# A change to a kernel

A Trainium2 kernel in Tile for eight cores. Each change is traced through the code before it is run; then its result is given, and at the end why.

## The inputs

From the reference program:

~~~python
D_MODEL = 1024
BATCH = 1
SEQ = 1024
DEPTH = 1
CHUNK = 64
HEAD_DIM = 64
RWKV_WIDTH = D_MODEL // 2
RWKV_HEADS = RWKV_WIDTH // HEAD_DIM
SC_WIDTH = D_MODEL // 4
SC_KERNEL = 3
CF_WIDTH = D_MODEL // 4
CF_KERNEL = 31
MIX_WIDTH = RWKV_WIDTH + SC_WIDTH + CF_WIDTH
IN_WIDTH = 3 * RWKV_WIDTH + 3 * SC_WIDTH + 2 * CF_WIDTH
DECAY_RANK = 64
ICLR_RANK = 64
GATE_RANK = 128
FFN_HIDDEN = ((8 * D_MODEL + 3 * 256 - 1) // (3 * 256)) * 256
NORM_EPS = 1e-6
LN_EPS = 1e-5
GN_EPS = 64e-5
kernel_name = "hymba_rwkv7_shortconv_conformer_trunk"
_drawn_inputs = setup_float32
def setup_float32(seed: int = 0) -> dict:
    key = jax.random.key(0)
    ks = iter(jax.random.split(key, 40))
    nrm = lambda shape, s: jax.random.normal(next(ks), shape, jnp.float32) * s
    unif = lambda shape: jax.random.uniform(next(ks), shape, jnp.float32)
    L = DEPTH
    return {
        "x": nrm((BATCH, SEQ, D_MODEL), 1.0),
        "w_in": nrm((L, D_MODEL, IN_WIDTH), D_MODEL ** -0.5),
        "mu_rkv": unif((L, 3 * RWKV_WIDTH)),
        "mu_wag": unif((L, 3, D_MODEL)),
        "w0": nrm((L, RWKV_WIDTH), 0.5),
        "w1": nrm((L, D_MODEL, DECAY_RANK), D_MODEL ** -0.5),
        "w2": nrm((L, DECAY_RANK, RWKV_WIDTH), 0.5 * DECAY_RANK ** -0.5),
        "a0": nrm((L, RWKV_WIDTH), 0.5),
        "a1": nrm((L, D_MODEL, ICLR_RANK), D_MODEL ** -0.5),
        "a2": nrm((L, ICLR_RANK, RWKV_WIDTH), 0.5 * ICLR_RANK ** -0.5),
        "g1": nrm((L, D_MODEL, GATE_RANK), D_MODEL ** -0.5),
        "g2": nrm((L, GATE_RANK, RWKV_WIDTH), GATE_RANK ** -0.5),
        "k_k": 0.85 + nrm((L, RWKV_WIDTH), 0.05),
        "k_a": 1.0 + nrm((L, RWKV_WIDTH), 0.05),
        "r_k": nrm((L, RWKV_HEADS, HEAD_DIM), 0.1),
        "lnx_g": 1.0 + nrm((L, RWKV_WIDTH), 0.05),
        "lnx_b": nrm((L, RWKV_WIDTH), 0.01),
        "sc_conv_w": nrm((L, SC_KERNEL, SC_WIDTH), SC_KERNEL ** -0.5),
        "cf_conv_w": nrm((L, CF_KERNEL, CF_WIDTH), CF_KERNEL ** -0.5),
        "cf_conv_b": nrm((L, CF_WIDTH), 0.01),
        "cf_ln_g": 1.0 + nrm((L, CF_WIDTH), 0.05),
        "cf_ln_b": nrm((L, CF_WIDTH), 0.01),
        "w_o": nrm((L, MIX_WIDTH, D_MODEL), MIX_WIDTH ** -0.5),
        "w_gate": nrm((L, D_MODEL, FFN_HIDDEN), D_MODEL ** -0.5),
        "w_up": nrm((L, D_MODEL, FFN_HIDDEN), D_MODEL ** -0.5),
        "w_down": nrm((L, FFN_HIDDEN, D_MODEL), FFN_HIDDEN ** -0.5),
        "pre_mix_g": 1.0 + nrm((L, D_MODEL), 0.05),
        "post_mix_g": 1.0 + nrm((L, D_MODEL), 0.05),
        "pre_ffn_g": 1.0 + nrm((L, D_MODEL), 0.05),
        "post_ffn_g": 1.0 + nrm((L, D_MODEL), 0.05),
    }
def setup_float32(seed=0):
    import zlib
    import numpy as np
    out = dict(_drawn_inputs(seed))
    spreads = {}
    factors = {'k_k': 64.0,
     'lnx_b': 21.553,
     'cf_conv_b': 7.924,
     'cf_ln_g': 2.705,
     'cf_ln_b': 22.234,
     'w1': 3.142,
     'w2': 3.128,
     'k_a': 3.255,
     'lnx_g': 4.107}
    for name, (base, spread) in spreads.items():
        noise = np.random.default_rng([zlib.crc32(name.encode()), seed]).standard_normal(out[name].shape)
        drawn = base * np.exp(spread * noise) if base else spread * noise
        out[name] = __import__('jax').numpy.asarray(drawn.astype(out[name].dtype))
    for name, factor in factors.items():
        out[name] = (out[name] * factor).astype(out[name].dtype)
    return out
def setup_inputs():
    return {k: jnp.asarray(v).astype(jnp.bfloat16) for k, v in setup_float32(0).items()}
~~~

## The kernel

This version passes the check below. Parts that the changes do not touch are left out, as marked.

~~~python
import numpy as np
import ml_dtypes
from concourse import mybir
from concourse.libnrt import PhysicalAddress, get_dma_mask_from_physical
from concourse.libnrt_rust import logical_to_physical_core_id
import concourse.bass as bass
AF = mybir.ActivationFunctionType
ALU = mybir.AluOpType
BF = mybir.dt.bfloat16
F32 = mybir.dt.float32
AX = mybir.AxisListType
G8 = [list(range(8))]
C8 = ("core_a", "core_b", "hbm")
def input_shard_spec():
    return {
        "w0": (None, C8),
        "a0": (None, C8),
        "k_k": (None, C8),
        "k_a": (None, C8),
        "lnx_g": (None, C8),
        "lnx_b": (None, C8),
        "r_k": (None, C8, None),
# ... lines 23 to 26 left out
def const_table():
    s = np.arange(128)[:, None]
    t = np.arange(128)[None, :]
    cols = {}
    cols["idn"] = (s == t)
    lo = (s <= 63).astype(np.float32)
    cols["tin"] = -((s <= t).astype(np.float32) - lo)
# ... lines 34 to 53 left out
    for k, v in cols.items():
        v = np.broadcast_to(np.asarray(v, dtype=np.float32), (128, np.asarray(v).shape[1]))
        off[k] = (o, o + v.shape[1])
        o += v.shape[1]
        out.append(v)
    return np.concatenate(out, axis=1).astype(ml_dtypes.bfloat16), off
def kernel(tc, ins, outs):
    nc = tc.nc
    V, S, PE, PL, SP = nc.vector, nc.scalar, nc.tensor, nc.gpsimd, nc.sync
    pid = SP.partition_id()
    tab, off = const_table()
    tab_d = nc.inline_tensor(tab, name="ctab")
# ... lines 66 to 69 left out
    pers = tc.alloc_tile_pool(name="pers", bufs=1)
    rw = tc.alloc_tile_pool(name="rw", bufs=1)
    early = tc.alloc_tile_pool(name="early", bufs=1, side="right")
    conv = tc.alloc_tile_pool(name="conv", bufs=1, side="right")
    ps = tc.alloc_tile_pool(name="ps", bufs=6, space=bass.MemoryType.PSUM)
    ps2 = tc.alloc_tile_pool(name="ps2", bufs=2, space=bass.MemoryType.PSUM)
    def T(pool, shape, dt, name, **k):
        return pool.tile(shape, dt, name=name, **k)
    def bank(name):
        return ps.tile([128, 512], F32, name=name, tag="b")
    def bank2(name):
        return ps2.tile([128, 512], F32, name=name, tag="cp")
    def bank2b(name):
        return ps2.tile([128, 1024], BF, name=name, tag="cp")
    def bankb(name):
        return ps.tile([128, 1024], BF, name=name, tag="b")
    ct = T(pers, [128, tab.shape[1]], BF, "ct")
    def cst(n):
        a, b = off[n]
        return ct[:, a:b]
    ww, wa = T(early, [128, 8, 64], BF, "ww"), T(early, [128, 8, 64], BF, "wa")
    wg1 = T(early, [128, 8, 128], BF, "wg1")
    pTb = T(pers, [128, 32], BF, "pTb")
    S.dma_start(out=ct[:, 0:642], in_=tab_d[:, 0:642])
    S.dma_start(out=pTb[:, 24:32], in_=ins["pre_mix_g"][0].rearrange("(p a) -> p a", a=8))
    S.preload_act_table_set("natural_log_exp_and_others")
    xo = T(pers, [128, 1024], BF, "xo")
    xh = T(early, [32, 1024], BF, "xh")
    xl = T(early, [128, 8], BF, "xl")
    SP.dma_start(out=xo[:], in_=x[bass.ds(pid * 128, 128), :])
    SP.dma_start(out=xl[:], in_=x[bass.ds(((pid + 7) % 8) * 128 + 127, 1), :].rearrange("o (p a) -> p (o a)", a=8))
    SP.dma_start(out=wg1[:], in_=ins["g1"][0].rearrange("(p a) n -> p a n", a=8))
    flag = T(early, [128, 1], F32, "flag")
    SP.dma_start(out=flag[:], in_=flag_d[bass.ds(pid, 1), :].to_broadcast([128, 1]))
    SP.dma_start(out=pTb[:, 0:24].rearrange("p (q a) -> p q a", q=3), in_=ins["mu_wag"][0].rearrange("q (p a) -> p q a", a=8))
    SP.dma_start(out=wa[:], in_=ins["a1"][0].rearrange("(p a) n -> p a n", a=8))
    SP.dma_start(out=ww[:], in_=ins["w1"][0].rearrange("(p a) n -> p a n", a=8))
    r1 = T(early, [128, 128], BF, "r1")
    zt = T(early, [128, 512], BF, "zt")
    V.memset(zt[:], 0.0)
    V.memset(r1[:], 0.0)
    r2 = T(early, [16, 128], BF, "r2")
    V.memset(r2[:], 0.0)
    wz2 = T(pers, [128, 64], BF, "wz2")
    wa2 = T(pers, [128, 64], BF, "wa2")
    w0z = T(pers, [128, 64], BF, "w0z")
    wg2 = T(pers, [128, 64], BF, "wg2")
    V.memset(wz2[:], 0.0)
    V.memset(wa2[:], 0.0)
    V.memset(w0z[:], 0.0)
    wrkv = T(early, [128, 8, 192], BF, "wrkv")
    for i in (1, 2, 0):
        SP.dma_start(out=wrkv[:, :, i * 64:(i + 1) * 64],
                     in_=w_in[:, bass.ds(pid * 64 + 512 * i, 64)].rearrange("(p a) n -> p a n", a=8))
    SP.dma_start(out=wz2[0:64, :], in_=ins["w2"][0])
    SP.dma_start(out=wa2[64:128, :], in_=ins["a2"][0])
    SP.dma_start(out=w0z[0:1, :], in_=ins["w0"][0].unsqueeze(0))
    SP.dma_start(out=wg2[:], in_=ins["g2"][0])
    SP.dma_start(out=r2[0:3, 0:64], in_=ins["mu_rkv"][0].rearrange("(q c) -> q c", q=3)[:, bass.ds(pid * 64, 64)])
    SP.dma_start(out=xh[:], in_=x[bass.ds(((pid + 7) % 8) * 128 + 96, 32), :])
    PL.dma_start(out=r1[32:40, :], in_=ins["pre_ffn_g"][0].rearrange("(a p) -> a p", p=128))
    PL.dma_start(out=r1[40:46, :], in_=ins["sc_conv_w"][0].rearrange("k (a p) -> (k a) p", p=128))
    PL.dma_start(out=r1[46:108, :], in_=ins["cf_conv_w"][0].rearrange("k (a p) -> (k a) p", p=128))
    PL.dma_start(out=r1[108:110, :], in_=ins["cf_conv_b"][0].rearrange("(a p) -> a p", p=128))
    PL.dma_start(out=r1[110:112, :], in_=ins["cf_ln_g"][0].rearrange("(a p) -> a p", p=128))
    PL.dma_start(out=r1[112:114, :], in_=ins["cf_ln_b"][0].rearrange("(a p) -> a p", p=128))
    def load_r2():
        l_ = []
        for j, n in enumerate(("w0", "a0", "k_k", "k_a", "r_k", "lnx_g", "lnx_b")):
            src = ins[n][0] if n == "r_k" else ins[n][0].unsqueeze(0)
            l_.append(PL.dma_start(out=r2[3 + j:4 + j, 0:64], in_=src))
        return l_
    wsc = T(conv, [128, 8, 1280], BF, "wsc")
    wo = T(pers, [128, 8, 1024], BF, "wo")
    gpo = T(pers, [128, 1024], BF, "gpo")
    gpf = T(pers, [128, 1024], BF, "gpf")
    def load_wo():
        l_ = [SP.dma_start(out=wo[:, b, :],
                           in_=ins["w_o"][0][0:512, :].rearrange("(R b p) n -> b R p n", b=4, p=16)[b]) for b in range(4)]
        l_ += [SP.dma_start(out=wo[:, 4 + 2 * b:6 + 2 * b, :],
                            in_=ins["w_o"][0][512 + 256 * b:768 + 256 * b, :].rearrange("(a p) n -> p a n", p=128))
               for b in range(2)]
        l_.append(SP.dma_start(out=gpo[:], in_=ins["post_mix_g"][0].partition_broadcast(128)))
        l_.append(SP.dma_start(out=gpf[:], in_=ins["post_ffn_g"][0].partition_broadcast(128)))
        return l_
    def load_wsc(i):
        return SP.dma_start(out=wsc[:, :, i * 256:(i + 1) * 256],
                            in_=w_in[:, 1536 + i * 256:1536 + (i + 1) * 256].rearrange("(p a) n -> p a n", a=8))
    OG = [(1, 2, 0, 512), (1, 2, 512, 1024), (4, 6, 0, 512), (2, 4, 0, 256), (6, 8, 0, 256), (4, 6, 512, 1024),
          (2, 4, 256, 640), (6, 8, 256, 640), (2, 4, 640, 1024), (6, 8, 640, 1024)]
    HB = [(i * 512, min(2816, (i + 1) * 512)) for i in range(6)]
    def const1(v, name):
        t_ = T(pers, [128, 1], F32, name)
        V.memset(t_[:], v)
        return t_[:]
    eps_rms = const1(1e-6, "eps_rms")
    eps_ln = const1(1e-5, "eps_ln")
    eps_gn = const1(64e-5, "eps_gn")
    mhalf = const1(-0.5, "mhalf")
    idn = cst("idn")
    pT = T(pers, [128, 128], F32, "pT")
    def sigmoid(dst, src, shape, name, bias=0.0, pool=rw, scale=-1.0):
        e_ = T(pool, shape, F32, name + "_e")
        S.activation(out=e_[:], in_=src, func=AF.Exp, scale=scale, bias=bias)
        S.activation(out=e_[:], in_=e_[:], func=AF.Ln, bias=1.0)
        S.activation(out=dst, in_=e_[:], func=AF.Exp, scale=-1.0)
# ... lines 176 to 191 left out
    wg11 = T(early, [128, 8, 128], BF, "wg11")
    muf = T(early, [128, 24], F32, "muf")
    gf = T(early, [128, 8], F32, "gf")
    rkv = [T(rw, [128, 4, 128], BF, n) for n in ("r_eo", "k_eo", "v_eo")]
    lsend = T(early, [128, 2, 128], BF, "lsend")
    lall = T(rw, [128, 8, 2, 128], BF, "lall")
    tw = T(early, [64, 128], F32, "tw")
    msend = T(rw, [64, 8, 128], BF, "msend")
    p2 = T(rw, [128, 16], F32, "p2")
    p3 = T(rw, [128, 8], F32, "p3")
    ET = mybir.EngineType
    def after(d_, name):
        tc.add_manual_dep(d_.ins, name, mybir.DependencyInfo(mybir.DependencyClass.Sync, mybir.DependencyReason.DATA))
    hb = [bank("tro%d" % n) for n in range(2)]
    xb = bank("xb")
    wb = bank("wb")
    dgh = T(early, [32, 32], BF, "dgh")
    gT = pTb[:, 24:32]
    xo3 = xo[:].rearrange("p (q a) -> p a q", a=8)
    xh3 = xh[:].rearrange("p (q a) -> p a q", a=8)
    man = tc.manual_schedule(engines={ET.PE, ET.DVE, ET.Activation})
    man.__enter__()
    V.memset(hs[:, :, 0:2], 0.0)
    def heat(n):
        for _ in range(n):
            PE.matmul(wb[:], lhsT=zt[:, 0:128], rhs=zt[:], start=True, stop=True)
    heat(10)
    V.tensor_copy(out=gf[:], in_=gT)
    V.tensor_copy(out=muf[:], in_=pTb[:, 0:24])
    S.activation(out=junk[:, 0:512], in_=xo[:, 0:512], func=AF.Square, accum_out=sso[:, 0:1])
    V.scalar_tensor_tensor(out=jv[:], in0=xo[:, 512:1024], scalar=1.0, in1=xo[:, 512:1024], op0=ALU.mult, op1=ALU.mult,
                           accum_out=ssd[:, 0:1])
    V.tensor_tensor(out=sso[:, 0:1], in0=sso[:, 0:1], in1=ssd[:, 0:1], op=ALU.add)
    S.activation(out=rso[:, 0:1], in_=sso[:, 0:1], func=AF.Ln, scale=1.0 / 1024, bias=eps_rms)
    S.activation(out=rso[:, 0:1], in_=rso[:, 0:1], func=AF.Exp, scale=-0.5)
    PL.tensor_tensor(out=wg11[:, 0:6], in0=wg1[:, 0:6], in1=pTb[:, 16:22].unsqueeze(2).to_broadcast([128, 6, 128]), op=ALU.mult)
    V.scalar_tensor_tensor(out=gl[:], in0=xl[:], scalar=1.0, in1=xl[:], op0=ALU.mult, op1=ALU.mult, accum_out=sl_[:])
    V.tensor_copy(out=sl2[:], in_=sl_[:])
    PE.matmul(xb[:, 0:1], lhsT=cst("one"), rhs=sl2[:], start=True, stop=True)
    S.activation(out=rl[:], in_=xb[:, 0:1], func=AF.Ln, scale=1.0 / 1024, bias=eps_rms)
    S.activation(out=rl[:], in_=rl[:], func=AF.Exp, scale=-0.5)
    for a in (6, 7):
        S.activation(out=wg11[:, a, :], in_=wg1[:, a, :], func=AF.Copy, scale=muf[:, 16 + a:17 + a])
    V.tensor_scalar(out=dgo[:], in0=idn, scalar1=rso[:, 0:1], scalar2=None, op0=ALU.mult)
    heat(2)
    for a in range(8):
        PE.matmul(hb[a // 4][:, (a % 4) * 128:(a % 4 + 1) * 128], lhsT=xo3[:, a, :], rhs=dgo[:], start=True, stop=True)
    V.scalar_tensor_tensor(out=gl[:], in0=xl[:], scalar=flag[:], in1=gT, op0=ALU.mult, op1=ALU.mult)
    V.tensor_scalar(out=hs[:, :, 1:2], in0=gl[:].unsqueeze(2), scalar1=rl[:], scalar2=None, op0=ALU.mult)
    for n, (a0_, a1_) in enumerate(((0, 2), (4, 6), (6, 8))):
        V.tensor_tensor(out=hs[:, a0_:a1_, 2:130],
                        in0=hb[a0_ // 4][:, (a0_ % 4) * 128:(a0_ % 4 + 2) * 128].rearrange("p (a t) -> p a t", a=2),
                        in1=gT[:, a0_:a1_].unsqueeze(2).to_broadcast([128, 2, 128]), op=ALU.mult)
    for a in (2, 3):
        S.activation(out=hs[:, a, 2:130], in_=hb[0][:, a * 128:(a + 1) * 128], func=AF.Copy, scale=gf[:, a:a + 1])
    coll = tc.collective(replica_groups=G8, shared_outs=[h_[:] for h_ in hg] + [lall[:]], sems=5)
    cc = coll.__enter__()
    def send(c):
        inc = cc.remote_dma_broadcast_einops(hg[c][:].rearrange("p r a t -> p r (a t)"),
                                             hs[:, 2 * c:2 * c + 2, :].rearrange("p a t -> p (a t)"),
                                             remote_sem=cc.sems[c], repeat="R p c -> S p R c")
        cc.wait_inc(cc.sems[c], inc, acquire=[hg[c][:]])
    for c in range(3):
        send(c)
    trig_h = cc.last_trigger.ins.name
    for d_ in load_r2():
        tc.add_manual_dep(d_.ins, trig_h, mybir.DependencyInfo(mybir.DependencyClass.NoSync, mybir.DependencyReason.DATA))
    pjb = {}
    def proj_mm(q, h, c):
        if c == 0:
            pjb[q, h] = bank("pj%d%d" % (q, h))
        b_ = pjb[q, h]
        for a_ in range(2):
            a = 2 * c + a_
            for p in range(2):
                rhs = hg[c][:].rearrange("p (h i q) a t -> p h q i a t", h=2, q=2)[:, h, p, :, a_, 1:130]
                PE.matmul(b_[p * 64:(p + 1) * 64, 0:258].rearrange("p (c t) -> p c t", t=129),
                          lhsT=wrkv[:, a, q * 64:(q + 1) * 64], rhs=rhs, start=(a == 0), stop=(a == 7))
    def proj_ev(q, h):
        pm = rw.tile([128, 2, 129], BF, name="pm", tag="pm", bufs=2)
        src = pjb[q, h][:, 0:258].rearrange("p (c t) -> p c t", t=129)
        V.tensor_scalar(out=pm[:], in0=src, scalar1=mu_q[q], scalar2=None, op0=ALU.mult)
        V.scalar_tensor_tensor(out=rkv[q][:, 2 * h:2 * h + 2, :], in0=src[:, :, 1:129], scalar=omu[q],
                               in1=pm[:, :, 0:128], op0=ALU.mult, op1=ALU.add)
    r_, k_, v_ = [t_[:].rearrange("p i t -> p (i t)") for t_ in rkv]
    def EO(name, dt=BF):
        t_ = T(rw, [128, 512], dt, name)
        return t_
    def eo3(t_):
        return t_.rearrange("p (i t) -> p i t", i=4)
    def lora2(rhs_j, w_, name, mk):
        b2 = mk(name)
        for p in range(2):
            PE.matmul(b2[p * 64:(p + 1) * 64, :].rearrange("p (i t) -> p i t", i=4), lhsT=w_[:],
                      rhs=lall[:, :, rhs_j, :].rearrange("p (i q) t -> p q i t", q=2)[:, p], start=True, stop=True)
        return b2
    def to_tok(src3, name):
        b2 = bankb("tt" + name)
        for i in range(4):
            PE.transpose(b2[:, i * 128:(i + 1) * 128], src3[:, i, :], idn)
        return b2
    def diag(eng, j):
        return eng.tensor_scalar(out=dg[:, j, :], in0=idn, scalar1=pT[:, 40 + j:41 + j], scalar2=1.0, op0=ALU.mult, op1=ALU.mult)
    sgc_e = T(conv, [128, 2, 160], F32, "sgc_e")
    uc = T(conv, [128, 2, 160], BF, "uc")
# ... lines 297 to 304 left out
    def v3c(b2, n):
        return b2[:, 0:2 * n].rearrange("p (c t) -> p c t", c=2)
    def proj(i, cbs=(0, 1)):
        if 0 in cbs:
            cst_[i] = bank2("sc%d" % i)
        b2 = cst_[i]
        for cb_ in cbs:
            for a in range(8):
                PE.matmul(b2[:, cb_ * 160:(cb_ + 1) * 160], lhsT=wsc[:, a, i * 256 + cb_ * 128:i * 256 + cb_ * 128 + 128],
                          rhs=hTo[:, a, :], start=(a == 0), stop=(a == 7))
        return v3c(b2, 160)
    def conv_a():
        S.activation(out=sgc_e[:], in_=v3c(cst_[4], 160), func=AF.Exp, scale=-1.0)
        S.activation(out=sgc_e[:], in_=sgc_e[:], func=AF.Ln, bias=1.0)
        S.activation(out=sgc_e[:], in_=sgc_e[:], func=AF.Exp, scale=-1.0)
    def conv_b():
        V.tensor_tensor(out=uc[:], in0=v3c(cst_[3], 160), in1=sgc_e[:], op=ALU.mult)
    def conv_c():
        S.copy(out=us[:], in_=proj(2))
    def conv_e():
        V.tensor_tensor(out=us[:], in0=v3c(cst_[1], 160), in1=us[:], op=ALU.mult)
    def conv_g():
        S.copy(out=gbs[:], in_=v3c(cst_[0], 160)[:, :, 32:160])
    def conv_h():
        b2 = bank2("cvs")
        for cb_ in range(2):
            for k in range(3):
                PE.matmul(b2[:, cb_ * 128:(cb_ + 1) * 128], lhsT=dg[:, k * 2 + cb_, :], rhs=us[:, cb_, 30 + k:158 + k],
                          start=(k == 0), stop=(k == 2))
        V.tensor_tensor(out=scT[:], in0=v3c(b2, 128), in1=gbs[:], op=ALU.mult)
    cvl = [(cb_, k) for cb_ in range(2) for k in range(31)]
    def conv_i(n):
        if "cvc" not in cst_:
            cst_["cvc"] = bank2("cvc")
        for _ in range(n):
            if not cvl:
                return
            cb_, k = cvl.pop(0)
            PE.matmul(cst_["cvc"][:, cb_ * 128:(cb_ + 1) * 128], lhsT=dg[:, 6 + k * 2 + cb_, :], rhs=uc[:, cb_, 2 + k:130 + k],
                      start=(k == 0), stop=(k == 30))
    def conv_j():
        for cb_ in range(2):
            S.activation(out=cu[:, cb_, :], in_=cst_["cvc"][:, cb_ * 128:(cb_ + 1) * 128], func=AF.Identity,
                         bias=pT[:, 108 + cb_:109 + cb_])
    def conv_mean(src, name):
        b2 = bank(name)
        for cb_ in range(2):
            PE.matmul(b2[:, 0:128], lhsT=cst("mean"), rhs=src[:, cb_, :], start=(cb_ == 0), stop=(cb_ == 1))
        return b2
    def conv_k(b2):
        V.tensor_tensor(out=xc[:], in0=cu[:], in1=b2[:, 0:128].unsqueeze(1).to_broadcast([128, 2, 128]), op=ALU.subtract)
        S.activation(out=xq[:], in_=xc[:], func=AF.Square)
    def conv_l(b2):
        S.activation(out=rc[:], in_=b2[:, 0:128], func=AF.Ln, bias=eps_ln)
        S.activation(out=rc[:], in_=rc[:], func=AF.Exp, scale=-0.5)
    def conv_m():
        PL.tensor_tensor(out=xc[:], in0=xc[:], in1=rc[:].unsqueeze(1).to_broadcast([128, 2, 128]), op=ALU.mult)
    def conv_n1():
        for cb_ in range(2):
            S.activation(out=xc[:, cb_, :], in_=xc[:, cb_, :], func=AF.Identity, scale=pT[:, 110 + cb_:111 + cb_],
                         bias=pT[:, 112 + cb_:113 + cb_])
    def conv_n2():
        S.activation(out=sl_e[:], in_=xc[:], func=AF.Exp, scale=-1.0)
        S.activation(out=sl_e[:], in_=sl_e[:], func=AF.Ln, bias=1.0)
        S.activation(out=sl_e[:], in_=sl_e[:], func=AF.Exp, scale=-1.0)
    def conv_o():
        V.tensor_tensor(out=cfT[:], in0=xc[:], in1=sl_e[:], op=ALU.mult)
    sq, tk, aE2, Bt, k2, Kt = EO("sq"), EO("tk"), EO("aE2"), EO("Bt"), EO("k2"), EO("Kt")
    E1, E2, E3, aa, gg = EO("E1"), EO("E2"), EO("E3"), EO("aa"), EO("gg")
    ri = EO("ri", F32)
    ze = T(rw, [128, 512], F32, "ze")
    ae = T(rw, [128, 512], F32, "ae")
    xc = ze[:, 0:256].rearrange("p (c t) -> p c t", c=2)
    sl_e = ze[:, 256:512].rearrange("p (c t) -> p c t", c=2)
    sg = T(rw, [128, 8, 64], BF, "sg")
    Dn = T(rw, [128, 4], F32, "Dn")
    AR = T(rw, [128, 4, 256], BF, "AR")
    vt = T(rw, [128, 8, 64], BF, "vt")
    vsum = T(rw, [128, 8], F32, "vsum")
    b1 = bank2b("pr1")
    PE.transpose(b1[:, 0:128], r1[:], idn)
    heat(2)
    V.tensor_tensor(out=dhT[:], in0=hs[:, :, 1:129], in1=hs[:, :, 2:130], op=ALU.subtract)
    V.tensor_tensor(out=ww1[:], in0=ww[:], in1=pTb[:, 0:8].unsqueeze(2).to_broadcast([128, 8, 64]), op=ALU.mult)
    V.tensor_tensor(out=wa1[:], in0=wa[:], in1=pTb[:, 8:16].unsqueeze(2).to_broadcast([128, 8, 64]), op=ALU.mult)
    lh, lg_ps = bank2("lh"), bank("lg")
    for a in range(8):
        PE.matmul(lg_ps[:, 0:128], lhsT=wg1[:, a, :], rhs=hs[:, a, 2:130], start=(a == 0), stop=False)
    for a in range(8):
        PE.matmul(lh[0:64, 0:128], lhsT=ww[:, a, :], rhs=hs[:, a, 2:130], start=(a == 0), stop=False)
        PE.matmul(lh[64:128, 0:128], lhsT=wa[:, a, :], rhs=hs[:, a, 2:130], start=(a == 0), stop=False)
    for a in range(8):
        PE.matmul(lg_ps[:, 0:128], lhsT=wg11[:, a, :], rhs=dhT[:, a, :], start=False, stop=(a == 7))
    for a in range(8):
        PE.matmul(lh[0:64, 0:128], lhsT=ww1[:, a, :], rhs=dhT[:, a, :], start=False, stop=(a == 7))
        PE.matmul(lh[64:128, 0:128], lhsT=wa1[:, a, :], rhs=dhT[:, a, :], start=False, stop=(a == 7))
    V.tensor_copy(out=pT[:], in_=b1[:, 0:128])
    dgl = [j for j in range(68) if j % 2 == 0]
    for j in dgl[:8]:
        diag(V, j)
    sigmoid(tw[:], lh[0:64, 0:128], [64, 128], "tw", pool=early, scale=-2.0)
    sigmoid(lsend[:, 1, :], lg_ps[:, 0:128], [128, 128], "tg", pool=early)
    V.tensor_copy(out=lsend[64:128, 0, :], in_=lh[64:128, 0:128])
    V.tensor_scalar(out=lsend[0:64, 0, :], in0=tw[:], scalar1=2.0, scalar2=-1.0, op0=ALU.mult, op1=ALU.add)
    inc = cc.remote_dma_broadcast_einops(lall[:].rearrange("p r j c -> p r (j c)"),
                                         lsend[:].rearrange("p j c -> p (j c)"),
                                         remote_sem=cc.sems[4], repeat="R p c -> S p R c")
    cc.wait_inc(cc.sems[4], inc, acquire=[lall[:]])
    send(3)
    trig = trig_l = cc.last_trigger.ins.name
    coll.__exit__(None, None, None)
    after(SP.dma_start(out=ct[:, 642:], in_=tab_d[:, 642:]), trig_l)
    for i in (4, 3, 2, 1, 0):
        after(load_wsc(i), trig_l)
    for d_ in load_wo():
        after(d_, trig_l)
    Zfs = {}
    for bs in (16, 32, 64):
        Zfs[bs] = T(rw, [128, 8, 128], BF, "Zf%d" % bs)
        tc.add_manual_dep(PL.memset(Zfs[bs][:], 0.0).ins, trig_l,
                          mybir.DependencyInfo(mybir.DependencyClass.NoSync, mybir.DependencyReason.DATA))
    for j in range(1, 68, 2):
        tc.add_manual_dep(diag(PL, j).ins, trig_l, mybir.DependencyInfo(mybir.DependencyClass.NoSync, mybir.DependencyReason.DATA))
    S.copy(out=hTo[:, :, 32:160], in_=hs[:, :, 2:130])
    V.tensor_copy(out=r2[:, 64:128], in_=r2[:, 0:64])
    for c in range(3):
        for q in (1, 2, 0):
            for h in range(2):
                proj_mm(q, h, c)
    PE.transpose(b1[:, 128:144], r2[:], idn[0:16, 0:16])
    V.tensor_copy(out=p2[:], in_=b1[:, 128:144])
    mu_q = [p2[:, i:i + 1] for i in range(3)]
    a0_, kk_, ka_, rk_, lg_, lb_ = [p2[:, i:i + 1] for i in (4, 5, 6, 7, 8, 9)]
    for i in range(3):
        V.tensor_scalar(out=p3[:, i:i + 1], in0=mu_q[i], scalar1=-1.0, scalar2=1.0, op0=ALU.mult, op1=ALU.add)
    V.tensor_scalar(out=p3[:, 3:4], in0=a0_, scalar1=-1.0, scalar2=None, op0=ALU.mult)
    V.tensor_scalar(out=p3[:, 4:5], in0=kk_, scalar1=-1.0, scalar2=None, op0=ALU.mult)
    V.tensor_scalar(out=p3[:, 5:6], in0=ka_, scalar1=-1.0, scalar2=1.0, op0=ALU.mult, op1=ALU.add)
    omu = [p3[:, i:i + 1] for i in range(3)]
    na0, nkk, omka = p3[:, 3:4], p3[:, 4:5], p3[:, 5:6]
    bh = bank2("trh")
    S.activation(out=junk[0:32, :], in_=xh[:], func=AF.Square, accum_out=sso[0:32, 1:2])
    S.activation(out=rso[0:32, 1:2], in_=sso[0:32, 1:2], func=AF.Ln, scale=1.0 / 1024, bias=eps_rms[0:32])
    S.activation(out=rso[0:32, 1:2], in_=rso[0:32, 1:2], func=AF.Exp, scale=-0.5)
    V.tensor_scalar(out=dgh[:], in0=idn[0:32, 0:32], scalar1=rso[0:32, 1:2], scalar2=flag[0:32], op0=ALU.mult, op1=ALU.mult)
    for a in range(8):
        PE.matmul(bh[:, a * 32:(a + 1) * 32], lhsT=xh3[:, a, :], rhs=dgh[:], start=True, stop=True)
    V.tensor_tensor(out=hTo[:, :, 0:32], in0=bh[:, 0:256].rearrange("p (a t) -> p a t", a=8),
                    in1=gT.unsqueeze(2).to_broadcast([128, 8, 32]), op=ALU.mult)
    zb = bank2("zb")
    for c8 in range(8):
        PE.matmul(zb[:, c8 * 64:(c8 + 1) * 64], lhsT=lall[:, c8, 0, :], rhs=wz2[:], start=True, stop=False)
        PE.matmul(zb[:, c8 * 64:(c8 + 1) * 64], lhsT=cst("one"), rhs=w0z[:], start=False, stop=True)
    S.activation(out=ze[:], in_=zb[:], func=AF.Exp, scale=-1.0)
    S.activation(out=ze[:], in_=ze[:], func=AF.Ln, bias=1.0)
    S.activation(out=sg[:].rearrange("p c j -> p (c j)"), in_=ze[:], func=AF.Exp, scale=-1.0, bias=mhalf)
    ab = lora2(0, wa2, "ab", bank2)
    S.activation(out=ae[:], in_=ab[:], func=AF.Exp, scale=-1.0, bias=na0)
    for j in dgl[8:16]:
        diag(V, j)
    dgl = dgl[16:]
    for q in (1, 2, 0):
        for h in range(2):
            proj_mm(q, h, 3)
    for h in range(2):
        proj_ev(1, h)
    cex = bank("cex")
    for c in range(8):
        p, i = c % 2, c // 2
        PE.matmul(cex[p * 64:(p + 1) * 64, i * 128:(i + 1) * 128], lhsT=sg[:, c, :], rhs=cst("tex"), start=True, stop=True)
    S.activation(out=sq[:], in_=k_, func=AF.Square, scale=kk_)
    S.activation(out=E3[:], in_=cex[:], func=AF.Exp)
    ssk = bank("ssk")
    PE.matmul(ssk[:], lhsT=cst("blk"), rhs=sq[:], start=True, stop=True)
    S.activation(out=ri[:], in_=ssk[:], func=AF.Ln)
    S.activation(out=ri[:], in_=ri[:], func=AF.Exp, scale=-0.5)
# ... lines 481 to 492 left out
    V.scalar_tensor_tensor(out=tk[:], in0=ri[:], scalar=1e12, in1=k_, op0=ALU.min, op1=ALU.mult)
    V.scalar_tensor_tensor(out=AR[:, :, 0:128], in0=eo3(tk[:]), scalar=nkk, in1=eo3(E3[:]), op0=ALU.mult, op1=ALU.mult)
    for h in range(2):
        proj_ev(0, h)
# ... lines 497 to 503 left out
        PE.matmul(o_, lhsT=sg[:, c, :], rhs=hl[:, 1:2], start=(c == 0), stop=True)
    gb = lora2(1, wg2, "gb", bank)
    proj(4)
    V.tensor_tensor(out=aE2[:], in0=aa[:], in1=E2[:], op=ALU.mult)
    V.scalar_tensor_tensor(out=Bt[:], in0=tk[:], scalar=kk_, in1=aE2[:], op0=ALU.mult, op1=ALU.mult)
    V.tensor_tensor(out=AR[:, :, 128:256], in0=eo3(r_), in1=eo3(E1[:]), op=ALU.mult)
    S.activation(out=Dn[:], in_=dnp[:, 0:4], func=AF.Exp)
# ... lines 511 to 515 left out
    AKT = T(rw, [128, 8, 2, 128], BF, "AKT")
# ... lines 517 to 519 left out
    U = T(rw, [128, 8, 128], BF, "U")
# ... lines 521 to 525 left out
    W = T(rw, [128, 8, 128], BF, "W")
    MT = T(rw, [128, 4, 64], BF, "MT")
    ND = T(rw, [128, 4, 64], F32, "ND")
    RW = T(rw, [128, 4, 128], BF, "RW")
# ... lines 530 to 537 left out
    s16 = cst("s16")
    b16 = cst("b16").rearrange("p (b j) -> p b j", j=16).unsqueeze(1)
    suiu = ct[:, off["su"][0]:off["iu"][1]]
    def par4(t_, p, i0=0, i1=4):
        return t_.rearrange("p (i q) t -> p q i t", q=2)[:, p, i0:i1]
    def cb(n, k):
        a = cst(n)
        return a.unsqueeze(1).to_broadcast([128, k, a.shape[1]])
    def level(dst, prods, nm):
        for h in range(2):
            b2 = bank(nm + str(h))
            for i in range(4):
                c = 4 * h + i
                PE.matmul(b2[:, i * 128:(i + 1) * 128], lhsT=prods[0][:, c, :], rhs=prods[1][:, c, :], start=True, stop=True)
            src = b2[:].rearrange("p (i t) -> p i t", i=4)
            V.tensor_copy(out=dst[:, 4 * h:4 * h + 2, :], in_=src[:, 0:2])
            S.copy(out=dst[:, 4 * h + 2:4 * h + 4, :], in_=src[:, 2:4])
    def clevel(dst, l_, src, nm, add):
        b2 = bank(nm)
        for c in range(8):
            o_ = b2[:, c * 16:(c + 1) * 16]
            PE.matmul(o_, lhsT=l_[:, c, :], rhs=s16 if src is None else src[:, c, :], start=True, stop=(add is None))
            if add is not None:
                PE.matmul(o_, lhsT=idn, rhs=s16 if add is True else add[:, c, :], start=False, stop=True)
        S.copy(out=dst[:], in_=b2[:, 0:128].rearrange("p (c j) -> p c j", j=16))
    def fill_g2(p, h):
        rows = slice(p * 64, (p + 1) * 64)
        b2 = bank("g2%d%d" % (p, h))
        for i in range(2):
            PE.matmul(b2[:, i * 256:(i + 1) * 256], lhsT=eo3(Kt[:])[rows, 2 * h + i, :], rhs=AR[rows, 2 * h + i, :], start=True, stop=True)
        o_ = par4(AKT[:].rearrange("p c k t -> p c (k t)"), p, 2 * h, 2 * h + 2)
        S.copy(out=o_, in_=b2[:].rearrange("p (i t) -> p i t", i=2))
        PL.tensor_tensor(out=o_, in0=o_, in1=suiu.unsqueeze(1).to_broadcast([128, 2, 256]), op=ALU.mult)
    def fill_tok(src, dst, name):
        b_ = to_tok(src, name)
        V.tensor_copy(out=dst, in_=b_[:, 0:512].rearrange("p (c j) -> p c j", j=64))
    def mix_part(j0, n, k=4):
        for j in range(j0, j0 + k):
            kb = (4, 5, 6, 7, 0, 1, 2, 3)[j]
            lhs = scT[:, kb - 4, :] if kb in (4, 5) else cfT[:, kb - 6, :] if kb in (6, 7) else mrecv[:, kb, :]
            PE.matmul(mixp[n][:], lhsT=lhs, rhs=wo[:, kb, n * 512:(n + 1) * 512], start=(j == 0), stop=(j == 7))
    def warm(n, name):
        wb = bank(name)
        for _ in range(n):
            PE.matmul(wb[:], lhsT=idn, rhs=ct[:, 0:512], start=True, stop=True)
    conv_a()
    for p in (1, 0):
# ... lines 585 to 590 left out
        V.tensor_tensor(out=par4(D1[:], p), in0=b23, in1=cb("d16", 4), op=ALU.mult)
    for p in range(2):
        rows = slice(p * 64, (p + 1) * 64)
        for h in range(2):
# ... lines 595 to 600 left out
            S.copy(out=o_, in_=b23[:, :, 128:256])
            PL.tensor_tensor(out=o_, in0=o_, in1=cb("iu", 2), op=ALU.mult)
    proj(3)
    proj(2)
    level(D2, (E1m, D1), "d2")
    level(E2m, (D1, E1m), "e2")
    V.tensor_reduce(out=vsum[:], in_=b3, axis=AX.X, op=ALU.add)
    V.tensor_scalar(out=vsum[:], in0=vsum[:], scalar1=1.0 / 64, scalar2=None, op0=ALU.mult)
    V.tensor_tensor(out=vt[:], in0=b3, in1=vsum[:].unsqueeze(2).to_broadcast([128, 8, 64]), op=ALU.subtract)
    conv_b()
    clevel(Ucs[0], D1, None, "uc1", True)
# ... lines 612 to 614 left out
    clevel(Ucs[1], D2, Ucs[0], "uc2", Ucs[0])
    V.tensor_scalar(out=k2[:], in0=aa[:], scalar1=ka_, scalar2=omka, op0=ALU.mult, op1=ALU.add)
    V.tensor_tensor(out=k2[:], in0=k2[:], in1=k_, op=ALU.mult)
    V.tensor_tensor(out=Kt[:], in0=k2[:], in1=E2[:], op=ALU.mult)
    proj(1, (1,))
    conv_e()
    for j in dgl:
        diag(V, j)
    V.scalar_tensor_tensor(out=rk2[:], in0=r_, scalar=rk_, in1=k2[:], op0=ALU.mult, op1=ALU.mult)
    clevel(Ucs[2], D4, Ucs[1], "uc4", Ucs[1])
    proj(0, (0,))
# ... lines 626 to 631 left out
    for h in range(4):
        cs = slice(2 * h, 2 * h + 2)
        (PL if h == 3 else V).tensor_tensor(out=U[:, cs].rearrange("p c (b j) -> p c b j", j=16), in1=b16.to_broadcast([128, 2, 8, 16]),
                                            in0=Ucs[4][:, cs].unsqueeze(2).to_broadcast([128, 2, 8, 16]), op=ALU.mult)
    for bs in (16, 32, 64):
        nb = 64 // bs
# ... lines 638 to 640 left out
        To = Tm[:].rearrange("p c (b q j) -> p c b q j", q=2, j=bs)
        mz = cst("mz%d" % bs).rearrange("p (b j) -> p b j", j=bs).unsqueeze(1).to_broadcast([128, 4, nb, bs])
        for h in range(2):
            cs = slice(4 * h, 4 * h + 4)
# ... lines 645 to 649 left out
        if bs == 16:
            b8 = [bankb("t8%d" % h) for h in range(2)]
            for h in range(2):
                for i in range(4):
                    PE.transpose(b8[h][:, i * 128:(i + 1) * 128], U[:, 4 * h + i, :], idn)
                S.copy(out=Tm[:, 4 * h:4 * h + 4], in_=b8[h][:, 0:512].rearrange("p (c t) -> p c t", c=4))
            conv_h()
            bon = bank("bon")
            PE.matmul(bon[:], lhsT=cst("blk"), rhs=rk2[:], start=True, stop=True)
            V.tensor_tensor(out=BG[:], in0=bon[:], in1=v_, op=ALU.mult)
            V.scalar_tensor_tensor(out=BG[:], in0=BG[:], scalar=lb_, in1=gg[:], op0=ALU.add, op1=ALU.mult)
            V.tensor_scalar(out=G2[:], in0=gg[:], scalar1=lg_, scalar2=None, op0=ALU.mult)
        if bs == 32:
            conv_i(14)
# ... lines 664 to 672 left out
        for h in range(2):
            cs = slice(4 * h, 4 * h + 4)
            b3 = bank("du%d%d" % (bs, h))
            for i in range(4):
                c = 4 * h + i
                o_ = b3[:, i * 64:(i + 1) * 64].rearrange("p (b j) -> p b j", j=bs)
                PE.matmul(o_, lhsT=Tm[:, c, :], rhs=Zv[:, c], start=True, stop=False)
                PE.matmul(o_, lhsT=idn, rhs=Uo[:, c, :, 1, :], start=False, stop=True)
            S.copy(out=Uo[:, cs, :, 1, :], in_=b3[:, 0:256].rearrange("p (c b j) -> p c b j", b=nb, j=bs))
        if bs < 64:
            for h in range(2):
                cs = slice(4 * h, 4 * h + 4)
                b4 = bank("dt%d%d" % (bs, h))
                for i in range(4):
                    c = 4 * h + i
                    o_ = b4[:, i * 64:(i + 1) * 64].rearrange("p (b j) -> p b j", j=bs)
                    PE.matmul(o_, lhsT=Zf[:, c, :], rhs=To[:, c, :, 0, :], start=True, stop=False)
                    PE.matmul(o_, lhsT=idn, rhs=To[:, c, :, 0, :], start=False, stop=True)
                fill_g2(1, h) if bs == 16 else conv_i(4)
                V.tensor_copy(out=To[:, cs, :, 0, :], in_=b4[:, 0:256].rearrange("p (c b j) -> p c b j", b=nb, j=bs))
    fill_tok(eo3(Bt[:]), Btok[:], "b")
# ... lines 694 to 700 left out
        PE.matmul(o_, lhsT=Btok[:, c, :], rhs=W[:, c, 64:128], start=True, stop=False)
        PE.matmul(o_, lhsT=Ktok[:, c, :], rhs=vt[:, c, :], start=False, stop=True)
# ... lines 703 to 712 left out
    gup = tc.alloc_tile_pool(name="gup", bufs=1, side="right", reuse_waits="tile")
    og = [T(gup, [128, r1_ - r0_, c1_ - c0_], BF, "og%d" % n) for n, (r0_, r1_, c0_, c1_) in enumerate(OG)]
    wgt, wup = [None] * 6, [None] * 6
    for i in range(5, -1, -1):
        for nm, lst in (("w_up", wup), ("w_gate", wgt)):
            lst[i] = gup.tile([128, 8, HB[i][1] - HB[i][0]], BF, name="%s%d" % (nm, i))
    def load_gu(i):
        a, b = HB[i]
        return [SP.dma_start(out=lst[i][:], in_=ins[nm][0][:, a:b].rearrange("(a p) n -> p a n", p=128))
                for nm, lst in (("w_gate", wgt), ("w_up", wup))]
    for i in range(3):
        load_gu(i)
    nb3 = nbk[:, 0:256].rearrange("p (i j) -> p i j", j=64)
    V.tensor_tensor(out=ND[64:128], in0=nb3[64:128], in1=Dn[64:128].unsqueeze(2).to_broadcast([64, 4, 64]), op=ALU.mult)
    V.tensor_copy(out=q[64:128, 0, :], in_=ND[64:128, 0, :])
    V.tensor_tensor(out=MT[:], in0=mtb[:, 0:256].rearrange("p (i j) -> p i j", j=64), in1=cb("eye", 4), op=ALU.add)
    V.tensor_tensor(out=ND[0:64, 1:4], in0=nb3[0:64, 1:4], in1=Dn[0:64, 1:4].unsqueeze(2).to_broadcast([64, 3, 64]), op=ALU.mult)
    def step(c):
        p, i = c % 2, c // 2
        rows = slice(p * 64, (p + 1) * 64)
        cp = bank("cp")
        np_, ni = (c + 1) % 2, (c + 1) // 2
        nrows = slice(np_ * 64, (np_ + 1) * 64)
        PE.matmul(cp[nrows, 0:64], lhsT=MT[rows, i, :], rhs=q[rows, i, :], start=True, stop=True)
        V.scalar_tensor_tensor(out=q[nrows, ni, :], in0=cp[nrows, 0:64], scalar=Dn[nrows, ni:ni + 1],
                               in1=ND[nrows, ni, :], op0=ALU.mult, op1=ALU.add)
    def y_mm(c, ybs):
        p, i = c % 2, c // 2
        rows = slice(p * 64, (p + 1) * 64)
        o_ = ybs[p][:, (i % 2) * 64:(i % 2) * 64 + 64]
        PE.matmul(o_, lhsT=ArbT[:, c, :], rhs=W[:, c, 64:128], start=True, stop=False)
        PE.matmul(o_, lhsT=AKT[:, c, 1, :], rhs=vt[:, c, :], start=False, stop=(c == 0))
        if c > 0:
            PE.matmul(o_, lhsT=RW[rows, i, :], rhs=q[rows, i, :], start=False, stop=True)
    def half(t_, h, p):
        return t_[:, 256 * h:256 * h + 256].rearrange("p (i q j) -> p q i j", q=2, j=64)[:, p]
    def post1(h, ybs):
        for p in range(2):
            S.activation(out=half(ysq, h, p), in_=ybs[p][:, 0:128].rearrange("p (i j) -> p i j", j=64), func=AF.Square)
    def post2(h):
        ss4, rs4 = ssy[:, 4 * h:4 * h + 4], rsy[:, 4 * h:4 * h + 4]
        V.tensor_reduce(out=ss4, in_=ysq[:, 256 * h:256 * h + 256].rearrange("p (c j) -> p c j", j=64), axis=AX.X, op=ALU.add)
        S.activation(out=rs4, in_=ss4, func=AF.Ln, scale=1.0 / 64, bias=eps_gn)
        S.activation(out=rs4, in_=rs4, func=AF.Exp, scale=-0.5)
    def post3(h, ybs):
        rs4 = rsy[:, 4 * h:4 * h + 4]
        for p in range(2):
            V.tensor_tensor(out=half(yn, h, p), in0=ybs[p][:, 0:128].rearrange("p (i j) -> p i j", j=64),
                            in1=rs4.rearrange("p (i q) -> p q i", q=2)[:, p].unsqueeze(2).to_broadcast([128, 2, 64]), op=ALU.mult)
        b2 = bankb("yT%d" % h)
        for i in range(2):
            PE.transpose(b2[:, i * 128:(i + 1) * 128], yn[:, 256 * h + i * 128:256 * h + (i + 1) * 128], idn)
        return b2
    def post4(h, b2):
        hs = slice(256 * h, 256 * h + 256)
        V.tensor_tensor(out=ym[:, hs], in0=b2[:, 0:256], in1=G2[:, hs], op=ALU.mult)
        for p in range(2):
            rows = slice(p * 64, (p + 1) * 64)
            o_ = msend[:].rearrange("p (i q) t -> p q i t", q=2)[:, p, 2 * h:2 * h + 2, :]
            V.tensor_tensor(out=o_, in0=eo3(ym[:])[rows, 2 * h:2 * h + 2, :], in1=eo3(BG[:])[rows, 2 * h:2 * h + 2, :], op=ALU.add)
    yb0 = [bank("yb0%d" % p) for p in range(2)]
    def rw_out(h):
        V.tensor_tensor(out=RW[:, 2 * h:2 * h + 2], in0=rwb[:].rearrange("p (i t) -> p i t", i=4)[:, 2 * h:2 * h + 2],
                        in1=AR[:, 2 * h:2 * h + 2, 128:256], op=ALU.add)
# ... lines 777 to 825 left out
        for d_ in load_gu(i):
# ... lines 827 to 831 left out
    late = tc.alloc_tile_pool(name="late", bufs=1, reuse_waits="tile")
    wdn = []
    for i, (a, b) in enumerate(HB):
        nb = (b - a) // 128
        t_ = late.tile([128, nb, 1024], BF, name="wdn%d" % i)
        d_ = SP.dma_start(out=t_[:], in_=ins["w_down"][0][a:b, :].rearrange("(a p) n -> p a n", p=128))
        after(d_, trig)
        wdn.append(t_)
    def rms_tail(banks, nm, also=None):
        ss = T(late, [128, 2], F32, nm + "ss")
        jk = late.tile([128, 2, 512], BF, name=nm + "jk", tag="jk")
# ... lines 843 to 860 left out
        V.scalar_tensor_tensor(out=x1b[:, n, :], in0=x1[:, n, :], scalar=rsm[:, 0:1], in1=xo[:, n * 512:(n + 1) * 512],
                               op0=ALU.mult, op1=ALU.add)
    for n in range(len(OG)):
        d_ = PL.memset(og[n][:], 0.0)
        tc.add_manual_dep(d_.ins, trig, mybir.DependencyInfo(mybir.DependencyClass.NoSync, mybir.DependencyReason.DATA))
    rs = rms_tail([x1b[:, 0, :], x1b[:, 1, :]], "x")
    dgr = T(late, [128, 128], BF, "dgr")
    V.tensor_scalar(out=dgr[:], in0=idn, scalar1=rs[:, 0:1], scalar2=None, op0=ALU.mult)
# ... lines 869 to 883 left out
        V.scalar_tensor_tensor(out=x1[:, n, :], in0=x1[:, n, :], scalar=rsm[:, 0:1], in1=xo[:, n * 512:(n + 1) * 512],
                               op0=ALU.mult, op1=ALU.add)
    V.tensor_scalar(out=gpf[:], in0=gpf[:], scalar1=32.0, scalar2=None, op0=ALU.mult)
    man.__exit__(None, None, None)
    fT = T(late, [128, 22, 128], BF, "fT")
    fo = [ps2.tile([128, 512], F32, name="fo%d" % n, tag="cp") for n in range(2)]
    for i, (a, b) in enumerate(HB):
# ... lines 891 to 897 left out
        sf = late.tile([128, 512], F32, name="sf", tag="sf", bufs=2)
        S.activation(out=sf[:, 0:nb * 128], in_=gbk[:, 0:nb * 128], func=AF.Silu)
        V.tensor_tensor(out=fT[:, 4 * i:4 * i + nb, :], in0=ubk[:, 0:nb * 128].rearrange("p (m t) -> p m t", t=128),
                        in1=sf[:, 0:nb * 128].rearrange("p (m t) -> p m t", t=128), op=ALU.mult)
# ... lines 902 to 916 left out
        V.tensor_tensor(out=tmf[:, n, :], in0=fo[n][:], in1=gpf[:, n * 512:(n + 1) * 512], op=ALU.mult)
    NP = 4
# ... lines 919 to 921 left out
        V.scalar_tensor_tensor(out=ob2[:, n, :], in0=tmf2[:, n, :], scalar=frs[:, 0:1], in1=x12[:, n, :], op0=ALU.mult, op1=ALU.add)
# ... lines 923 to 941 left out
    def put(n):
        r0_, r1_, c0_, c1_ = OG[n]
        SP.dma_start(out=out[r0_ * 128:r1_ * 128, c0_:c1_].rearrange("(r p) c -> p r c", p=128), in_=og[n][:])
# ... lines 945 to 953 left out
~~~

## The check

Each version is built for the chip and then run in the instruction-level simulator with its race detector on. The run must end, and the outputs must be finite and agree with the reference within bounds. A version can fail by a data race, a semaphore race, a deadlock, NaN or inf, wrong values, a read of memory that it has not written, or a refusal by the build. The simulator fills memory that was never written with NaN and refuses most reads of bytes that still belong to an earlier tile. Tile gives a tile its slot at its first write; tiles of one tag take their slots in the order in which the code first writes them, while other ready work may be reordered; a deadlock over slots is found when the kernel is built. The race detector takes semaphore waits and drains, with what follows from them, as order. Queue order serves between TensorE's matmuls and transposes, except in the row-tile case below; on another engine it does not order a compute instruction's write after an earlier compute instruction's read, whatever the distance. It also counts as data races, when nothing orders them, two engines on one PSUM bank and 32-partition quadrant, reads included; two matmuls from different row tiles of one tiling mode into one bank and quadrant; and two Pool instructions in which different Q7 cores both read or both write the same 16 partitions, the cores being counted from each operand's start partition. A wait on an engine's compute instruction covers its earlier compute instructions. Most reads of SBUF or PSUM bytes last written under another tensor's name are refused, padding included.

## Change 1, to the kernel above

~~~diff
--- before.py
+++ after.py
@@ -121,24 +121,24 @@
     for i in (1, 2, 0):
         SP.dma_start(out=wrkv[:, :, i * 64:(i + 1) * 64],
                      in_=w_in[:, bass.ds(pid * 64 + 512 * i, 64)].rearrange("(p a) n -> p a n", a=8))
+    SP.dma_start(out=r2[0:3, 0:64], in_=ins["mu_rkv"][0].rearrange("(q c) -> q c", q=3)[:, bass.ds(pid * 64, 64)])
     SP.dma_start(out=wz2[0:64, :], in_=ins["w2"][0])
     SP.dma_start(out=wa2[64:128, :], in_=ins["a2"][0])
     SP.dma_start(out=w0z[0:1, :], in_=ins["w0"][0].unsqueeze(0))
     SP.dma_start(out=wg2[:], in_=ins["g2"][0])
-    SP.dma_start(out=r2[0:3, 0:64], in_=ins["mu_rkv"][0].rearrange("(q c) -> q c", q=3)[:, bass.ds(pid * 64, 64)])
     SP.dma_start(out=xh[:], in_=x[bass.ds(((pid + 7) % 8) * 128 + 96, 32), :])
-    PL.dma_start(out=r1[32:40, :], in_=ins["pre_ffn_g"][0].rearrange("(a p) -> a p", p=128))
-    PL.dma_start(out=r1[40:46, :], in_=ins["sc_conv_w"][0].rearrange("k (a p) -> (k a) p", p=128))
-    PL.dma_start(out=r1[46:108, :], in_=ins["cf_conv_w"][0].rearrange("k (a p) -> (k a) p", p=128))
-    PL.dma_start(out=r1[108:110, :], in_=ins["cf_conv_b"][0].rearrange("(a p) -> a p", p=128))
-    PL.dma_start(out=r1[110:112, :], in_=ins["cf_ln_g"][0].rearrange("(a p) -> a p", p=128))
-    PL.dma_start(out=r1[112:114, :], in_=ins["cf_ln_b"][0].rearrange("(a p) -> a p", p=128))
-    def load_r2():
-        l_ = []
-        for j, n in enumerate(("w0", "a0", "k_k", "k_a", "r_k", "lnx_g", "lnx_b")):
-            src = ins[n][0] if n == "r_k" else ins[n][0].unsqueeze(0)
-            l_.append(PL.dma_start(out=r2[3 + j:4 + j, 0:64], in_=src))
-        return l_
+    for j, n in enumerate(("a0", "k_k", "k_a", "r_k", "lnx_g", "lnx_b")):
+        src = ins[n][0] if n == "r_k" else ins[n][0].unsqueeze(0)
+        PL.dma_start(out=r2[4 + j:5 + j, 0:64], in_=src)
+    def load_r1():
+        return [
+            PL.dma_start(out=r1[32:40, :], in_=ins["pre_ffn_g"][0].rearrange("(a p) -> a p", p=128)),
+            PL.dma_start(out=r1[40:46, :], in_=ins["sc_conv_w"][0].rearrange("k (a p) -> (k a) p", p=128)),
+            PL.dma_start(out=r1[46:108, :], in_=ins["cf_conv_w"][0].rearrange("k (a p) -> (k a) p", p=128)),
+            PL.dma_start(out=r1[108:110, :], in_=ins["cf_conv_b"][0].rearrange("(a p) -> a p", p=128)),
+            PL.dma_start(out=r1[110:112, :], in_=ins["cf_ln_g"][0].rearrange("(a p) -> a p", p=128)),
+            PL.dma_start(out=r1[112:114, :], in_=ins["cf_ln_b"][0].rearrange("(a p) -> a p", p=128)),
+        ]
     wsc = T(conv, [128, 8, 1280], BF, "wsc")
     wo = T(pers, [128, 8, 1024], BF, "wo")
     gpo = T(pers, [128, 1024], BF, "gpo")
@@ -216,12 +216,12 @@
         for _ in range(n):
             PE.matmul(wb[:], lhsT=zt[:, 0:128], rhs=zt[:], start=True, stop=True)
     heat(10)
-    V.tensor_copy(out=gf[:], in_=gT)
-    V.tensor_copy(out=muf[:], in_=pTb[:, 0:24])
     S.activation(out=junk[:, 0:512], in_=xo[:, 0:512], func=AF.Square, accum_out=sso[:, 0:1])
     V.scalar_tensor_tensor(out=jv[:], in0=xo[:, 512:1024], scalar=1.0, in1=xo[:, 512:1024], op0=ALU.mult, op1=ALU.mult,
                            accum_out=ssd[:, 0:1])
     V.tensor_tensor(out=sso[:, 0:1], in0=sso[:, 0:1], in1=ssd[:, 0:1], op=ALU.add)
+    V.tensor_copy(out=gf[:], in_=gT)
+    V.tensor_copy(out=muf[:], in_=pTb[:, 0:24])
     S.activation(out=rso[:, 0:1], in_=sso[:, 0:1], func=AF.Ln, scale=1.0 / 1024, bias=eps_rms)
     S.activation(out=rso[:, 0:1], in_=rso[:, 0:1], func=AF.Exp, scale=-0.5)
     PL.tensor_tensor(out=wg11[:, 0:6], in0=wg1[:, 0:6], in1=pTb[:, 16:22].unsqueeze(2).to_broadcast([128, 6, 128]), op=ALU.mult)
@@ -254,7 +254,7 @@
     for c in range(3):
         send(c)
     trig_h = cc.last_trigger.ins.name
-    for d_ in load_r2():
+    for d_ in load_r1():
         tc.add_manual_dep(d_.ins, trig_h, mybir.DependencyInfo(mybir.DependencyClass.NoSync, mybir.DependencyReason.DATA))
     pjb = {}
     def proj_mm(q, h, c):
@@ -382,7 +382,6 @@
     vt = T(rw, [128, 8, 64], BF, "vt")
     vsum = T(rw, [128, 8], F32, "vsum")
     b1 = bank2b("pr1")
-    PE.transpose(b1[:, 0:128], r1[:], idn)
     heat(2)
     V.tensor_tensor(out=dhT[:], in0=hs[:, :, 1:129], in1=hs[:, :, 2:130], op=ALU.subtract)
     V.tensor_tensor(out=ww1[:], in0=ww[:], in1=pTb[:, 0:8].unsqueeze(2).to_broadcast([128, 8, 64]), op=ALU.mult)
@@ -398,10 +397,18 @@
     for a in range(8):
         PE.matmul(lh[0:64, 0:128], lhsT=ww1[:, a, :], rhs=dhT[:, a, :], start=False, stop=(a == 7))
         PE.matmul(lh[64:128, 0:128], lhsT=wa1[:, a, :], rhs=dhT[:, a, :], start=False, stop=(a == 7))
-    V.tensor_copy(out=pT[:], in_=b1[:, 0:128])
-    dgl = [j for j in range(68) if j % 2 == 0]
-    for j in dgl[:8]:
-        diag(V, j)
+    V.tensor_copy(out=r2[:, 64:128], in_=r2[:, 0:64])
+    PE.transpose(b1[:, 128:144], r2[:], idn[0:16, 0:16])
+    V.tensor_copy(out=p2[:], in_=b1[:, 128:144])
+    mu_q = [p2[:, i:i + 1] for i in range(3)]
+    a0_, kk_, ka_, rk_, lg_, lb_ = [p2[:, i:i + 1] for i in (4, 5, 6, 7, 8, 9)]
+    for i in range(3):
+        V.tensor_scalar(out=p3[:, i:i + 1], in0=mu_q[i], scalar1=-1.0, scalar2=1.0, op0=ALU.mult, op1=ALU.add)
+    V.tensor_scalar(out=p3[:, 3:4], in0=a0_, scalar1=-1.0, scalar2=None, op0=ALU.mult)
+    V.tensor_scalar(out=p3[:, 4:5], in0=kk_, scalar1=-1.0, scalar2=None, op0=ALU.mult)
+    V.tensor_scalar(out=p3[:, 5:6], in0=ka_, scalar1=-1.0, scalar2=1.0, op0=ALU.mult, op1=ALU.add)
+    omu = [p3[:, i:i + 1] for i in range(3)]
+    na0, nkk, omka = p3[:, 3:4], p3[:, 4:5], p3[:, 5:6]
     sigmoid(tw[:], lh[0:64, 0:128], [64, 128], "tw", pool=early, scale=-2.0)
     sigmoid(lsend[:, 1, :], lg_ps[:, 0:128], [128, 128], "tg", pool=early)
     V.tensor_copy(out=lsend[64:128, 0, :], in_=lh[64:128, 0:128])
@@ -426,22 +433,16 @@
     for j in range(1, 68, 2):
         tc.add_manual_dep(diag(PL, j).ins, trig_l, mybir.DependencyInfo(mybir.DependencyClass.NoSync, mybir.DependencyReason.DATA))
     S.copy(out=hTo[:, :, 32:160], in_=hs[:, :, 2:130])
-    V.tensor_copy(out=r2[:, 64:128], in_=r2[:, 0:64])
     for c in range(3):
         for q in (1, 2, 0):
             for h in range(2):
                 proj_mm(q, h, c)
-    PE.transpose(b1[:, 128:144], r2[:], idn[0:16, 0:16])
-    V.tensor_copy(out=p2[:], in_=b1[:, 128:144])
-    mu_q = [p2[:, i:i + 1] for i in range(3)]
-    a0_, kk_, ka_, rk_, lg_, lb_ = [p2[:, i:i + 1] for i in (4, 5, 6, 7, 8, 9)]
-    for i in range(3):
-        V.tensor_scalar(out=p3[:, i:i + 1], in0=mu_q[i], scalar1=-1.0, scalar2=1.0, op0=ALU.mult, op1=ALU.add)
-    V.tensor_scalar(out=p3[:, 3:4], in0=a0_, scalar1=-1.0, scalar2=None, op0=ALU.mult)
-    V.tensor_scalar(out=p3[:, 4:5], in0=kk_, scalar1=-1.0, scalar2=None, op0=ALU.mult)
-    V.tensor_scalar(out=p3[:, 5:6], in0=ka_, scalar1=-1.0, scalar2=1.0, op0=ALU.mult, op1=ALU.add)
-    omu = [p3[:, i:i + 1] for i in range(3)]
-    na0, nkk, omka = p3[:, 3:4], p3[:, 4:5], p3[:, 5:6]
+    PE.transpose(b1[:, 0:128], r1[:], idn)
+    V.tensor_copy(out=pT[:], in_=b1[:, 0:128])
+    dgl = [j for j in range(68) if j % 2 == 0]
+    for j in dgl[:8]:
+        diag(V, j)
+    dgl = dgl[8:]
     bh = bank2("trh")
     S.activation(out=junk[0:32, :], in_=xh[:], func=AF.Square, accum_out=sso[0:32, 1:2])
     S.activation(out=rso[0:32, 1:2], in_=sso[0:32, 1:2], func=AF.Ln, scale=1.0 / 1024, bias=eps_rms[0:32])
@@ -460,9 +461,6 @@
     S.activation(out=sg[:].rearrange("p c j -> p (c j)"), in_=ze[:], func=AF.Exp, scale=-1.0, bias=mhalf)
     ab = lora2(0, wa2, "ab", bank2)
     S.activation(out=ae[:], in_=ab[:], func=AF.Exp, scale=-1.0, bias=na0)
-    for j in dgl[8:16]:
-        diag(V, j)
-    dgl = dgl[16:]
     for q in (1, 2, 0):
         for h in range(2):
             proj_mm(q, h, 3)
~~~

### Trace

1. Hunks in diff order.
   - Hunk 1 moves the `mu_rkv` DMA into `r2[0:3, 0:64]` ahead of four other SP loads. It issues six PL loads of `r2` rows 4 to 9 at once, drops the `w0` row (row 3), and turns the `r1` loads into `load_r1()`.
   - Hunk 2 moves the `gf` and `muf` copies behind the `sso` add on DVE.
   - Hunk 3 calls `load_r1()` instead of `load_r2()`, with a NoSync edge on `trig_h`.
   - Hunk 4 removes the early `PE.transpose(b1[:, 0:128], r1[:], idn)`.
   - Hunk 5 removes the `pT` copy, `dgl` and eight `diag(V, j)` calls. In their place come the `r2` duplicate, its transpose into `b1[:, 128:144]`, `p2` and `p3`.
   - Hunk 6 puts the `r1` transpose, the `pT` copy, `dgl`, eight diags and `dgl = dgl[8:]` behind the `proj_mm` loop for c = 0..2.
   - Hunk 7 removes the second group of eight diags after `ae`.

2. Hunk 1, rows of `r2`. The loop has j = 0..5 and writes `r2[4 + j:5 + j, 0:64]`: j = 0 gives row 4 (`a0`), j = 2 gives row 6 (`k_a`), j = 5 gives row 9 (`lnx_b`). The readers take columns (4, 5, 6, 7, 8, 9) of `p2` as a0, kk, ka, rk, lg, lb, so the numbering agrees. Is row 3 needed? `mu_q` takes columns 0 to 2, and no printed line reads column 3; the decay bias goes through `w0z`, loaded separately. Row 3 still holds bytes, from `V.memset(r2[:], 0.0)`, so the 16-row transpose reads zeros there and no NaN. The shapes fit: [1, 64] for `unsqueeze(0)`, and for `r_k` the same source form as before. This closes.

3. Hunk 2. `gf` is read by the ACT copies for a in (2, 3), and `muf` by the ACT copies into `wg11[:, a, :]`. Both come later in the code than the moved copies, and Tile places the semaphores. The DVE add on `sso` waits for ACT's `accum_out`, and that ACT instruction needs only `xo`. No ring of waits arises.

4. Hunk 5, `r2` and `p2`. `V.tensor_copy(out=r2[:, 64:128], in_=r2[:, 0:64])` is preceded by the memset and seven DMAs. Then PE transposes [16, 128] into [128, 16] in `b1[:, 128:144]`, bf16 on both sides, with a 16×16 identity. Does a DVE read of `b1` meet a PE write? The `p2` copy follows the transpose and is ordered by Tile, and the `r1` transpose into the same bank follows the copy. The Trainium skill's PSUM page says that a 2-byte transpose overwrites and never accumulates, so neither block disturbs the other. The 16 and 128 columns are both even unit-step runs. `p3` then has inputs written earlier, and `omu`, `na0`, `nkk`, `omka` keep their definitions before `proj_ev` and `ae`.

5. Slots of tag "cp", two buffers. `b1` takes one and `lh` the other; "trh" and "zb" come later. The last reader of `b1` is now the `pT` copy, which stands before `bh = bank2("trh")` in the code. PE therefore never needs the third "cp" tile before issuing the `r1` transpose. No slot cycle is added.

6. `dgl`. Even j makes 34 entries. The old code issued 8, then 8, then `dgl[16:]`, which is 18, for 34 in all. The new one issues 8, then the 26 left at `for j in dgl:` ahead of `conv_h`. All 34 even slots of `dg` are written before `conv_h` and `conv_i` read them. The numbers close.

7. Hunk 6 against the lines that did not move. The helper reads the transposed constants:
   `eng.tensor_scalar(out=dg[:, j, :], in0=idn, scalar1=pT[:, 40 + j:41 + j], ...)`.
   The odd j run on Pool in the unmoved loop
   `for j in range(1, 68, 2): tc.add_manual_dep(diag(PL, j).ins, trig_l, ...)`.
   This loop stands after the `Zfs` memsets and before `S.copy(out=hTo[:, :, 32:160], ...)`. The only printed write of `pT` is now `V.tensor_copy(out=pT[:], in_=b1[:, 0:128])`, and hunk 6 places it after the `S.copy` and the 18 `proj_mm` calls. Is the read now ahead of the write in the code?

8. By hand: j = 1 reads `pT[:, 41:42]`, j = 33 reads `pT[:, 73:74]`, and j = 67 reads `pT[:, 107:108]`. That is 34 Pool instructions, each traced before any write of `pT`. In the old text the `pT` copy stood before both sigmoids, hence before this loop, and gave a read-after-write edge. Now there is no earlier write to depend on. The later DVE copy instead gets a write-after-read edge on these Pool reads, so Tile holds the copy behind the reads and cannot reorder them into a good order.

9. Could anything else supply the bytes? `pT = T(pers, [128, 128], F32, "pT")` has no memset beside it. The manual edge goes only to `trig_l` and names a send, not `pT`. The lines left out between the allocation of `pT` and this point (176 to 191, 297 to 304) are not shown; no printed line writes `pT` earlier. The old kernel needed no earlier write, because its copy covered all 128 columns.

10. What does the machine meet? `pT` has no slot before its first write, or, if an address is already fixed, its bytes were never written under that name. Either way the scalar operand is unwritten memory, filled with NaN in the simulator. If it ran on, NaN would go into odd `dg` slots, then through `conv_h` and `conv_i` into `scT` and `cfT`; the refused read comes first.

11. `load_r1()` writes rows 32 to 113 of `r1` before the new transpose, and `V.memset(r1[:], 0.0)` covers the rest. The later DVE diags and `conv_j` read `pT` after its copy. These close.

12. Ranking. The moved `r2`, `p2` and `dgl` parts hold together. The certain fault on every schedule is the Pool loop over odd j reading `pT` ahead of its only printed write. The forecast is a refused read of never-written memory, with a complaint at the build about a tile without a slot as the lesser alternative.

Verdict before the run: it reads memory that it has not written, or goes out of bounds (chance of passing: 3 in 100).

### Result

The version read memory that it had not written, or went out of bounds.

~~~text
concourse.bass_interp.WorkerFailure: Worker process crashed during simulation: 1 (exit code 1), 2 (exit code 1), 3 (exit code 1), 8 (exit code 1)
Worker 1 raised RuntimeError: Attempt to read data for sbuf tensor pT_174 (id: 31) accessed memory that's uninitialized
(The other workers' errors are in this exception's `raised`, and on stderr.)
~~~

## Trying a fix

Step 7 of the trace found this fault. The message's pT_174 is `pT`, met uninitialized by worker 1, and the workers listed are 1, 2, 3 and 8. A repair must put the Pool loop over odd j behind the `pT` copy; moving the copy earlier would undo the change's late `r1` transpose.

~~~diff
--- before.py
+++ after.py
@@ -431,6 +431,4 @@
         tc.add_manual_dep(PL.memset(Zfs[bs][:], 0.0).ins, trig_l,
                           mybir.DependencyInfo(mybir.DependencyClass.NoSync, mybir.DependencyReason.DATA))
-    for j in range(1, 68, 2):
-        tc.add_manual_dep(diag(PL, j).ins, trig_l, mybir.DependencyInfo(mybir.DependencyClass.NoSync, mybir.DependencyReason.DATA))
     S.copy(out=hTo[:, :, 32:160], in_=hs[:, :, 2:130])
     for c in range(3):
@@ -440,4 +438,6 @@
     PE.transpose(b1[:, 0:128], r1[:], idn)
     V.tensor_copy(out=pT[:], in_=b1[:, 0:128])
+    for j in range(1, 68, 2):
+        tc.add_manual_dep(diag(PL, j).ins, trig_l, mybir.DependencyInfo(mybir.DependencyClass.NoSync, mybir.DependencyReason.DATA))
     dgl = [j for j in range(68) if j % 2 == 0]
     for j in dgl[:8]:
~~~

All 34 odd diags now follow the copy in the code, so each gets a read-after-write wait, and `conv_h` and `conv_i` still come later. Pool now waits for DVE, hence for PE and the peers' data of c = 0..2, but those sends stand earlier, so no ring closes. Slot counts stay. The remaining risk is a fault in the moved `r2` and `b1` parts that the early stop hid; it weighs little. Chance of passing: 88 in 100.

The patched version passed the check.

The run confirms the cause, and the moved `r2`, `p2`, `p3` and `b1` parts pass together with the patch; it was not run on a chip. The patch cures the fault. That Pool can no longer scale the odd slots before the `proj_mm` calls of c = 0..2 comes from the change's late `pT` copy, not from the patch. The loop could also stand elsewhere between the `pT` copy and `conv_h`.

## Why change 1 failed

The deciding rule is that a scalar operand must be written earlier in the code than it is read. It follows from the code with Tile's tracking, which takes dependencies in traced order; the message confirms it. Before the change the `pT` copy stood ahead of both `sigmoid` calls, and so ahead of the Pool loop.

A chip would be harmed too (not run): Pool would scale the identity by whatever bytes `pT` held.

The trace in hindsight. Steps 7 to 9 decided it, and the cause was the real one. The count in step 4 holds: the printed writes into `r2` before the duplicating copy are the memset, one `mu_rkv` DMA and six row DMAs. Step 9 left open whether left-out lines wrote `pT` earlier; the message settles that none covered the bytes read. The doubt in step 12, a complaint at the build, is settled: the program was built and the simulator refused the read. The patched version also shows that the `r2` move, the missing `w0` row and the recounted `dgl` of steps 2, 4, 5 and 6 pass the check together.

To carry over. When a change moves the write of a constants tile later, find every reader of that tile on every engine, helper calls such as `diag` included, and check that each still stands after the write in the code.
